# A change to a kernel

A Trainium2 kernel in raw Bass. Each change is traced through the code before it is run; then its result is given, and at the end why.

## The inputs

From the reference program:

~~~python
D_MODEL = 1024
BATCH = 1
SEQ = 128
DEPTH = 2
DEC_BATCH = 1
DEC_SEQ = 256
PAST_LEN = 128
GRID_W = 64
Q_BLOCK = 128
ROPE_BASE = 10000.0
NORM_EPS = 1e-6
DIFF_HEADS = 4
DIFF_QK_DIM = 32
DIFF_V_DIM = 2 * DIFF_QK_DIM
MLA_HEADS = 4
MLA_Q_RANK = 256
MLA_KV_RANK = 128
MLA_NOPE_DIM = 64
MLA_ROPE_DIM = 32
MLA_V_DIM = 64
GQA_HEADS = 8
GQA_KV_HEADS = 2
GQA_HEAD_DIM = 64
GQA_GROUP = GQA_HEADS // GQA_KV_HEADS
MIX_WIDTH = DIFF_HEADS * DIFF_V_DIM + MLA_HEADS * MLA_V_DIM + GQA_HEADS * GQA_HEAD_DIM
IN_SIZES = (DIFF_HEADS * 2 * DIFF_QK_DIM, DIFF_HEADS * 2 * DIFF_QK_DIM, DIFF_HEADS * DIFF_V_DIM,
            MLA_Q_RANK, MLA_KV_RANK, MLA_ROPE_DIM,
            GQA_HEADS * GQA_HEAD_DIM, GQA_KV_HEADS * GQA_HEAD_DIM, GQA_KV_HEADS * GQA_HEAD_DIM)
PEER_HEADS = 8
PEER_N_KEYS = 128
PEER_N_EXPERTS = PEER_N_KEYS * PEER_N_KEYS
PEER_KEY_DIM = 256
PEER_TOPK = 16
PEER_BLOCK = 128
kernel_name = "hybrid_diffusion_peer_trunk_step"
~~~

The reference program's inputs, by name, type and shape:

~~~text
x_prompt: float32 [1, 128, 1024]
x_sample: float32 [1, 256, 1024]
c: float32 [1, 1024]
cache_diff_k: float32 [1, 2, 128, 4, 2, 32]
cache_diff_v: float32 [1, 2, 128, 4, 64]
cache_mla_ckv: float32 [1, 2, 128, 128]
cache_mla_krope: float32 [1, 2, 128, 32]
cache_gqa_k: float32 [1, 2, 128, 2, 64]
cache_gqa_v: float32 [1, 2, 128, 2, 64]
c_ctx: float32 [1024]
w_mod: float32 [2, 1024, 6144]
b_mod: float32 [2, 6144]
w_in: float32 [2, 1024, 1952]
diff_lambda: float32 [2, 4, 32]
diff_subln_g: float32 [2, 64]
mla_q_norm_g: float32 [2, 256]
mla_kv_norm_g: float32 [2, 128]
mla_w_uq: float32 [2, 256, 384]
mla_w_ukv: float32 [2, 128, 512]
gqa_q_norm_g: float32 [2, 64]
gqa_k_norm_g: float32 [2, 64]
w_out: float32 [2, 1024, 1024]
ln1_g: float32 [2, 1024]
ln1_b: float32 [2, 1024]
ln2_g: float32 [2, 1024]
ln2_b: float32 [2, 1024]
peer_wq: float32 [2, 1024, 2048]
peer_keys: float32 [2, 8, 2, 128, 128]
peer_u: float32 [2, 16384, 1024]
peer_v: float32 [2, 16384, 1024]
~~~

## The kernel

This version passes the check below. Parts that the changes do not touch are left out, as marked.

~~~python
import itertools
import math
from contextlib import ExitStack
import concourse.bass as bass
from concourse import mybir
F32 = mybir.dt.float32
I32 = mybir.dt.int32
U32 = mybir.dt.uint32
ALU = mybir.AluOpType
ACT = mybir.ActivationFunctionType
X = mybir.AxisListType.X
P = 128
D = 1024
KT = D // P
L = 2
# ... lines 16 to 19 left out
N_EXP = 128 * 128
TOPK = 16
R_HEADS = 8
SLOTS = R_HEADS * TOPK
AQ, AK, AV, CQ, CKV, KR, GQ, GK, GV, WIN = 0, 256, 512, 768, 1024, 1152, 1184, 1696, 1824, 1952
# ... lines 25 to 30 left out
WQ_T = 8
MOD_T = 4
UQ_N = 384
# ... lines 34 to 56 stand in the diff
    return c / len(win_pieces(x[1], x[2])) if x[0] == "win" else c
PREP_PIECES = {"P": 2, "S": 4}
# ... lines 59 to 61 left out
def ln1_steps(l, s, b):
    return [("ln1", l, s, b, 0), ("h_t", l, s, b, 0)]
def win_pieces(l, s):
    return range(2) if (l, s) == (1, "S") else (len(BLOCKS[s]),)
def win_steps(l, s):
    if (l, s) == (1, "S"):
        return soon_steps(l, s)
    out = []
    for n in WIN_ORDER:
        out += [("win", l, s, n, j) for j in win_pieces(l, s)]
        if n == 4:
            out += [("prep", l, s, b, 0) for b in BLOCKS[s]]
        if n == 7:
            out += [("prep", l, s, b, i) for b in BLOCKS[s] for i in range(1, max(PREP_PIECES[s] - 1, 2))]
    if s == "S":
        out += [("prep", l, s, b, 3) for b in BLOCKS[s]]
    return out
# ... lines 79 to 83 left out
    out = [("win", l, s, WIN_ORDER[i], 1) for i in range(SOON)] + tiles(3)
    return out + preps(0) + tiles(4, 5) + preps(1) + tiles(6, 7) + preps(2, 3)
def key_steps(l, s):
    out = [("k_t", l, s, b, 0) for b in BLOCKS[s]]
    if s == "S":
        out += [("cache_t", l, s, 0, 0)]
    return out + [("kv_mla", l, s, 0, 0)]
def block_steps(l, s, b):
    out = [("q_t", l, s, b, 0), ("q_rope", l, s, b, 0), ("qm_t", l, s, b, 0)]
    out += [("heads", l, s, b, i) for i in range(MATS + HEAD_TURNS)]
    out += [("mix", l, s, b, 0), ("h_t", l, s, b, 1)]
    out += [("wout", l, s, b, n) for n in range(OUT_T)]
    out += [("ln_x", l, s, b, i) for i in range(3)] + [("ln_h", l, s, b, 0), ("h_t", l, s, b, 2)]
    for n in range(WQ_T + 1):
        out += [("route", l, s, b, n)]
        if n >= 2:
# ... lines 100 to 106 stand in the diff
    return [("mod", l, "", row, c) for row in rows_ for c in range(MOD_T)]
def fill(steps, fillers, after):
    out, todo, due = [], list(fillers), 0
    for x in steps:
        out.append(x)
        due += after.get(x[0], 0)
# ... lines 113 to 156 stand in the diff
    p, s1, s2 = ln1_steps(0, "P", 0), ln1_steps(0, "S", 1), ln1_steps(0, "S", 2)
    win = win_steps(0, "P")
    first = mod_steps(0, (1, 0))
    steps = [("cond", 0, "", 0, 0)] + first[:2] + p[:1] + first[2:] + [("madd", 0, "", 0, 0), ("cols", 0, "", 0, 0)] + p[1:]
# ... lines 161 to 167 stand in the diff
                  {"k_t": 1, "kv_mla": 1, "q_t": 1, "qm_t": 2, "heads": 0.45})
    steps += prompt[mix:project] + [("madd", 0, "", 0, 2), ("cols", 0, "", 0, 1)] + fill(prompt[project:norm], s1[1:] + s2[1:] + rest[2:4], {"ln_x": 2})
    steps += fill(prompt[norm:cut], rest[4:] + [("madd", 0, "", 0, 3), ("cols", 1, "", 0, 0)], {"route": 1, "topk": 0.5, "pick": 4})
# ... lines 171 to 194 stand in the diff
    st = {"P": 0, "S": 1}.get(s, int(b > 0))
    return tuple(16 * l + (2 * r + st if r < 6 else 6 + r) for r in
                 {("ln_x", 0): (2,), ("ln_x", 2): (6, 7), ("fin", 0): (5,), ("fin", 2): (8, 9)}.get((kind, e), ()))
def with_rows(steps):
    def after(i, x):
        kind, l, s, b, e = x
# ... lines 201 to 204 left out
    for i, x in enumerate(steps):
        for j in rows_wanted(x):
# ... lines 207 to 209 left out
            at = max([after(i, x)] + mods[-1:]) + 1
# ... lines 211 to 213 left out
    return [y for i, x in enumerate(steps) for y in put.get(i, []) + [x]]
STEPS = with_rows(plan())
# ... lines 216 to 222 stand in the diff
def banks_used(x):
    kind, l, s, i, e = x
    if early_mod(x):
        return 0, 0
    if kind == "heads":
# ... lines 228 to 246 stand in the diff
        return None
    if kind == "win" and i in WIN_ORDER[3:5]:
# ... lines 249 to 252 left out
def load_plan():
    at = list(enumerate(STEPS))
    steps_at = {x: i for i, x in at}
    tiles = []
    for i, (kind, l, s, b, e) in at:
        if kind == "mod" and not early_mod((kind, l, s, b, e)):
            tiles.append([("mod", l, MOD_T * b + e), i, i])
        if kind == "win" and e == win_pieces(l, s)[0]:
            tiles.append([("win", l, b), i, steps_at[kind, l, s, b, win_pieces(l, s)[-1]]])
# ... lines 262 to 273 left out
    for n, tile in enumerate(tiles):
        what, first, last = tile
        slot = spare_slot(what, first)
        if slot is None:
            slot, ring = ring % WRING, ring + 1
        turns[slot] = turns.get(slot, 0) + 1
        issue = 0
        if slot in used:
# ... lines 282 to 292 left out
def trunk_program(nc, t_in, t_out):
    with ExitStack() as ctx:
        def sb(name, shape, dt=F32):
            return ctx.enter_context(nc.sbuf_tensor(name, shape, dt))
        def ps(name, shape):
# ... lines 298 to 304 stand in the diff
        hT = sb("hT", [P, KT, 3 * P])
        wide = sb("wide", [P, 4096])
        tok = sb("tok", [P, D])
        tmp = sb("tmp", [P, 1280])
        area = sb("area", [P, AREA])
        cache = sb("cache", [P, CA_N])
        ident = sb("ident", [P, P])
# ... lines 312 to 322 left out
        sel = sb("sel", [P, 32])
        plus = sb("plus", [P, 8])
# ... lines 325 to 337 stand in the diff
        trb = ps("trb", [P, 512])
        ob = ps("ob", [P, 512])
        def cut(t, at, shape):
            n = int(math.prod(shape))
            v = t[:, at:at + n]
            if len(shape) == 2:
                v = v.rearrange("p (a b) -> p a b", b=shape[1])
            if len(shape) == 3:
                v = v.rearrange("p (a b c) -> p a b c", b=shape[1], c=shape[2])
            return v
# ... lines 348 to 355 stand in the diff
                out.append(cut(area, at, shape))
                at += int(math.prod(shape))
# ... lines 358 to 361 left out
                                                  (512,))
# ... lines 363 to 369 stand in the diff
        cond_e = area[0:2 * KT, L * P + P:L * P + 2 * P]
        t1, t2 = tmp[:, 0:640], tmp[:, 640:1280]
        tile_slots = [wt[:, i, :] for i in range(WRING)] + [area[:, KV + i * WIN:KV + (i + 1) * WIN] for i in range(2)]
# ... lines 373 to 386 stand in the diff
        cond_in = sem("cond_in")
        rows_used = sem("rows_used")
        mods_zero = sem("mods_zero")
# ... lines 390 to 396 stand in the diff
        x_in = sem("x_in")
        mm_full = sem("mm_full")
        mm_free = sem("mm_free")
        t_full = sem("t_full")
        t_free = sem("t_free")
# ... lines 402 to 413 left out
        gate_diff = sem("gate_diff")
# ... lines 415 to 428 stand in the diff
        y_ready = sem("y_ready")
# ... lines 430 to 432 left out
        def counter():
            seen = {}
            def count(name, n=1):
                seen[name] = seen.get(name, 0) + n
# ... lines 437 to 443 stand in the diff
            for dst, src in ((ident[:], t_in["ident"]), (cond_rows, t_in["cond"])):
                sp.dma_start(dst, src).then_inc(cond_in, 16)
            sp.dma_start(x[:, 0, :], t_in["x_prompt"]).then_inc(xp_in, 16)
            sp.wait_ge(mods_zero, 1)
            for ll in range(L):
                for st in range(2):
                    sp.dma_start(mods[16 * ll + st:16 * ll + 12:2, :], t_in["b_mod"][ll]).then_inc(mods_in, 16)
                sp.dma_start(mods[16 * ll + 12:16 * ll + 16, :], t_in["ln"][ll].rearrange("n c d -> (n c) d")
                             ).then_inc(mods_in, 16)
            sp.wait_ge(mod_full, 5)
            for i, (_, _, ring, n, what) in enumerate(loads):
                if ring == "tile":
                    to, free_at = tile_uses[n][3], tile_uses[n][5]
                    if free_at >= 0:
                        sp.wait_ge(mm_free, mm_after[free_at])
                    src = t_in["w_" + what[0]][what[1], what[2]]
                    sp.dma_start(tile_slots[to][:, 0:src.shape[-1]], src).then_inc(w_in_slot[to], 16)
                if i == WRING - 1:
                    for dst, src in ((x[:, 1, :], t_in["x_sample"][0:P, :]), (x[:, 2, :], t_in["x_sample"][P:2 * P, :])):
                        sp.dma_start(dst, src).then_inc(x_in, 16)
                if i == WRING + 1:
                    for dst, src in ((gain[:], t_in["gain"].partition_broadcast(P)),
                                     (dlam, t_in["dlam"].partition_broadcast(P)), (rope[:], t_in["rope"]),
                                     (iota[:], t_in["iota"])):
                        sp.dma_start(dst, src).then_inc(const_in, 16)
                if ring == "cache":
                    if n > 0:
                        end = max(i for i, y in enumerate(STEPS) if y[0] == "wout" and y[1] == n - 1 and y[3] == 2 and y[4] == 0)
                        sp.wait_ge(mm_free, mm_after[end])
                    sp.dma_start(cache[:], t_in["cache"][n]).then_inc(cache_in, 16)
            ys = 0
            for b, dst in ((0, t_out["y_prompt"]), (1, t_out["y_sample"][0:P, :]), (2, t_out["y_sample"][P:2 * P, :])):
                ys += 1
                sp.wait_ge(y_ready, ys)
                sp.dma_start(dst, x[:, b, :]).then_inc(y_stored, 16)
# ... lines 479 to 522 stand in the diff
            tile = sums = 0
# ... lines 524 to 529 left out
            def t_bank(u):
                if u >= 1:
                    pe.wait_ge(t_free, u)
                return trb
            def weights():
                nonlocal tile
                at_slot, turn = tile_uses[tile][3:5]
# ... lines 537 to 543 stand in the diff
                j = max(b - 1, 0)
                cols = slice(j * P, (j + 1) * P)
                if kind == "cond":
                    pe.wait_ge(cond_in, 32)
                    pe.wait_ge(cond_silu, 1)
                    pe.transpose(t_bank(t)[:, 0:16], cond_rows, ident[0:16, 0:16]).then_inc(t_full, 1)
                if kind == "mod":
                    k = n("mods") - 1
                    early = early_mod((kind, l, s, b, e))
                    if k == 0:
                        pe.wait_ge(t_free, 1)
                    if early:
                        if sums > 0:
                            pe.wait_ge(mods_summed, sums)
                        at_mod, turn = mod_place(k)
# ... lines 559 to 564 left out
                    at = 30 - 16 * l - 2 * b
# ... lines 566 to 705 left out
                    def values(m, kb):
                        own = kb < NB
                        src = proj(B[kb]) if own else cache
                        if m < 8:
                            c = (AV if own else CA_V) + 64 * (m // 2)
                        elif m < 12:
                            return vm[:, kb, 64 * (m - 8):64 * (m - 7)]
                        else:
                            c = (GV if own else CA_GV) + 64 * ((m - 12) // 4)
                        return src[:, c:c + 64]
# ... lines 716 to 731 left out
                if kind == "route":
# ... lines 733 to 745 left out
                    def scored():
                        use, w = at_wq[e - 1]
                        bank = mm_bank(at_s)
                        pe.wait_ge(mm_free, use + 1)
# ... lines 750 to 755 left out
                    if e < WQ_T:
# ... lines 757 to 800 stand in the diff
            def link(ins):
                ins.then_inc(a_seq, 1)
                act.wait_ge(a_seq, n("a_seq"))
# ... lines 804 to 823 stand in the diff
                j = max(b - 1, 0)
                cols = slice(j * P, (j + 1) * P)
                if kind == "cond":
                    bank = t_wait(t)
                    act.wait_ge(mods_zero, 2)
                    act.activation(csp[:, :, 30:32], bank[:, 0:16].rearrange("p (s c) -> p c s", s=2), ACT.Copy
                                   ).then_inc(t_free, 1)
                if (kind, l, s) == ("k_t", 0, "P"):
                    act.wait_ge(lam_dots, 2 * L)
                    act.activation(small[:, 8:8 + 2 * L], small[:, 0:2 * L], ACT.Exp).then_inc(lam_exp, 1)
# ... lines 834 to 848 left out
                if kind == "h_t" and e != 1:
# ... lines 850 to 852 left out
                    for half in range(2):
                        bank = t_wait(t + half)
                        for q in range(4):
                            kt = 4 * half + q
                            m = act.activation(hT[:, kt, b * P:(b + 1) * P], bank[:, q * P:(q + 1) * P], ACT.Identity,
                                               bias=c[:, kt, st:st + 1], scale=c[:, kt, 2 + st:3 + st])
# ... lines 859 to 936 left out
                if kind == "route":
# ... lines 938 to 947 left out
                    if e > 1:
# ... lines 949 to 977 stand in the diff
            n = counter()
            def link(ins):
                ins.then_inc(v_seq, 1)
                v.wait_ge(v_seq, n("v_seq"))
# ... lines 982 to 1039 left out
                link(v.tensor_tensor(p3, a, c, ALU.add))
            def row():
# ... lines 1042 to 1048 stand in the diff
            id4 = ident[:].rearrange("p (g c) -> p g c", g=4)
            link(v.tensor_tensor(sel[:], id4[:, 0], id4[:, 1], ALU.add))
# ... lines 1051 to 1060 left out
            v.wait_ge(mods_in, 16 * 3 * L)
# ... lines 1062 to 1072 left out
            def lambda_ends():
                v.wait_ge(lam_exp, 1)
                for l in range(L):
# ... lines 1076 to 1082 stand in the diff
                p = proj(b) if kind == "prep" else None
                full += banks_used((kind, l, s, b, e))[0] if kind != "heads" else 0
                if kind == "mod" and not early_mod((kind, l, s, b, e)):
# ... lines 1086 to 1090 left out
                    v.tensor_tensor(mods[:, cs_], mods[:, cs_], mmb[mm % 2][:, 0:256], ALU.add).then_inc(mod_added, 1)
                if kind == "mod" and early_mod((kind, l, s, b, e)):
                    n("early")
                if kind == "madd":
                    v.wait_ge(mod_full, n("early", 0))
# ... lines 1096 to 1202 left out
                if kind == "topk":
                    v.wait_ge(mm_free, at_scores[e] + 1)
                    halves = [(i, 2 * e + i, rs[:, e % 2, i, :]) for i in range(2)]
# ... lines 1206 to 1226 left out
                if kind == "pick":
                    i, nh = e % 2, R_HEADS // 2
# ... lines 1229 to 1236 stand in the diff
                        link(v.tensor_scalar(bit[:, sl], pairs, 4, None, ALU.logical_shift_right))
# ... lines 1238 to 1243 left out
                    link(v.tensor_tensor(eq, eq, i16f[:, h0:h0 + nh, i, :].unsqueeze(2).to_broadcast([P, nh, TOPK, 16]),
# ... lines 1245 to 1262 stand in the diff
                        link(v.reciprocal(sums, sums))
# ... lines 1264 to 1307 stand in the diff
                                                    op0=ALU.mult, op1=ALU.add))
                        moments(z)
                    if e == 2:
                        affine(x[:, b, :], z, row, row)
                        v.sem_inc(rows_used, 2)
                        if l == L - 1:
                            v.sem_inc(y_ready, 1)
# ... lines 1315 to 1317 left out
def _tiled(w, width):
    import numpy as np
    layers, rows, cols = w.shape
# ... lines 1321 to 1372 left out
    t_in = {k: nc.dram_tensor(f"in_{k}", v.shape, F32, kind="ExternalInput").ap() for k, v in arrays.items()}
# ... lines 1374 to 1381 left out
~~~

## The check

Each version is built for the chip and then run in the instruction-level simulator with its race detector on. The run must end, and the outputs must be finite and agree with the reference within bounds. A version can fail by a data race, a semaphore race, a deadlock, NaN or inf, wrong values, a read of memory that it has not written, or a refusal by the build. The simulator fills memory that was never written with NaN and refuses most reads of bytes that still belong to an earlier tile. The race detector takes semaphore waits and drains, with what follows from them, as order. Queue order serves between TensorE's matmuls and transposes, except in the row-tile case below; on another engine it does not order a compute instruction's write after an earlier compute instruction's read, whatever the distance. It also counts as data races, when nothing orders them, two engines on one PSUM bank and 32-partition quadrant, reads included; two matmuls from different row tiles of one tiling mode into one bank and quadrant; and two Pool instructions in which different Q7 cores both read or both write the same 16 partitions, the cores being counted from each operand's start partition. A wait on an engine's compute instruction covers its earlier compute instructions. Most reads of SBUF or PSUM bytes last written under another tensor's name are refused, padding included.

## Change 1, to the kernel above

~~~diff
--- before.py
+++ after.py
@@ -34,23 +34,27 @@
 UKV_N = 512
 MATS = 20
 SCALE = [32 ** -0.5] * 8 + [96 ** -0.5] * 4 + [64 ** -0.5] * 8
-RING = 15
+RING = 8
 WRING = 3
 HALF = SLOTS // 2
-PART = SLOTS // 4
-TOKS = P // PART
-STRIP = PART * PART // TOKS
+TOKS = 32
+PER = P // TOKS
+RUN = SLOTS // PER
+PAIR = 2
+PAIRS = SLOTS // PAIR
+CHAIN = 16
 GELU_C = (2 / math.pi) ** 0.5
+GELU_A = 0.044715
 RROWS = 2
 BLOCKS = {"P": (0,), "S": (1, 2)}
 KEYS = {"P": 1, "S": 3}
 KV = 3840
-AREA = KV + 4224
+AREA = KV + 3968
 def lambda_init(l):
     return 0.8 - 0.6 * math.exp(-0.3 * l)
 COST = {"mod": 2.8, "madd": 1.3, "cols": 1.5, "ln1": 5.5, "h_t": 2.5, "win": 6.8, "prep": (1.2, 7, 2.6, 3), "k_t": 2, "q_t": 4, "q_rope": 1.5,
         "qm_t": 1, "cache_t": 2, "kv_mla": 5, "heads": 2, "mix": 1, "wout": 3.6, "ln_x": (2.5, 5.2, 2.5),
-        "ln_h": 5.2, "route": 1.5, "topk": 4.7, "pick": (4.4, 6.5, 4.4, 6.5), "fin": (1.3, 6.5, 2.5), "idx_t": 1}
+        "ln_h": 5.2, "route": 1.5, "topk": 4.7, "pick": (4.4, 6.5, 4.4, 6.5), "fin": (1.3, 6.5, 2.5), "idx_t": 1, "out": 1}
 def cost_of(x):
     c = COST[x[0]]
     c = c[x[4]] if type(c) is tuple else c
@@ -100,7 +104,7 @@
             out += [("topk", l, s, b, n - 2)]
         if n - 2 == R_HEADS // 2 - 1:
             out += [("pick", l, s, b, i) for i in (0, 1)]
-        if n == WQ_T - 1:
+        if n == (R_HEADS // 2 + 1 if (l, b) == (0, 0) else WQ_T - 1):
             out += [("idx_t", l, s, b, 0)]
     return out + [("topk", l, s, b, R_HEADS - 1)] + [("pick", l, s, b, i) for i in (2, 3)] + [("idx_t", l, s, b, 1)]
 def mod_steps(l, rows_=range(6)):
@@ -113,44 +117,54 @@
         out += todo[:int(due)]
         todo, due = todo[int(due):], due % 1
     return out + todo
-BEHIND = 4
-LEAD = PART + 2 * BEHIND
-BLEND = "u" * LEAD + ("vvvv" + "uuuu") * ((SLOTS - LEAD) // 4) + "v" * (SLOTS - (SLOTS - LEAD))
-H_BACK = 96
-PACE = {"u": 0.5, "v": 1.0}
-def weave(l, b, side, beside=()):
+BEHIND = 1
+OUT_BEHIND = 3
+HALF_RUN = RUN // 2
+EARLY_RUNS = ((0, 0, HALF_RUN), (1, 0, HALF_RUN), (0, HALF_RUN, RUN), (1, HALF_RUN, RUN), (2, 0, RUN), (3, 0, RUN))
+RUNS = [EARLY_RUNS] + [tuple((c, 0, RUN) for c in range(PER))] * (3 * L - 1)
+ORDER = [[(c, m) for c, m0, m1 in runs for m in range(m0, m1)] for runs in RUNS]
+H_RUNS = list(itertools.accumulate((len(runs) for runs in RUNS), initial=0))
+def block_pairs(l, b):
+    runs = {}
+    at = 0
+    for n, (c, m0, m1) in enumerate(RUNS[3 * l + b]):
+        runs[at] = n
+        at += m1 - m0
     out = []
-    cost, done = sum(cost_of(x) for x in side if x not in beside), 0
-    count = {"u": 0, "v": 0}
-    acts_due = []
-    ahead = [0.0] + list(itertools.accumulate(PACE[kind] for kind in BLEND[4:]))
-    def gathers_to(n):
-        while sum(count.values()) < n:
-            at = sum(count.values())
-            kind = BLEND[at]
-            k = count[kind]
-            run = len(BLEND[at:n]) - len(BLEND[at:n].lstrip(kind))
-            if kind == "v":
-                run = -(-run // 4) * 4
-            run = min(run, k // PART * PART + PART - k)
-            if kind == "u" and acts_due:
-                run = min(run, acts_due[0] - k)
-            out.append((kind, l, "", b, (k, run)))
-            count[kind] += run
-            if acts_due and (count["u"] == acts_due[0] or kind == "v" and count["u"] == SLOTS):
-                out.append(("act", l, "", b, acts_due.pop() // PART - 1))
-            if kind == "u" and count[kind] % PART == 0:
-                out.append(("gelu", l, "", b, count[kind] // PART - 1))
-                acts_due.append(count[kind] + BEHIND)
-    gathers_to(4)
+    for p in range(PAIRS + BEHIND):
+        k = PAIR * p
+        now = []
+        if p < PAIRS:
+            if k in runs:
+                now.append(("h_b", l, "", b, runs[k]))
+            now.append(("u", l, "", b, k))
+        if p >= BEHIND:
+            now.append(("v", l, "", b, k - PAIR * BEHIND))
+        if k == (PER - 1) * RUN + PAIR * OUT_BEHIND:
+            now.append(("out", l, "", b, 0))
+        out.append(now)
+    return out
+def weave(l, b, side):
+    pairs = block_pairs(l, b)
+    out, at = [], 0
+    cost, done = sum(cost_of(x) for x in side), 0
+    searched = ("idx_t", l, "P" if b == 0 else "S", b, 1)
+    def pairs_to(n):
+        nonlocal at
+        if searched in side and searched not in out:
+            n = min(n, RUN // PAIR)
+        while at < n:
+            out.extend(pairs[at])
+            at += 1
+    pairs_to(1)
     for x in side:
         out.append(x)
-        done += 0 if x in beside else cost_of(x)
-        gathers_to(4 + sum(w <= ahead[-1] * done / cost + 1e-6 for w in ahead[1:]))
-    gathers_to(2 * SLOTS)
+        done += cost_of(x)
+        pairs_to(1 + int((PAIRS - 1) * done / cost + 1e-6))
+    pairs_to(len(pairs))
     return out
 def fins(l, b):
-    return [("fin", l, "", b, i) for i in range(3)]
+    return [("out", l, "", b, 1)] + [("fin", l, "", b, i) for i in range(3)]
 def early_mod(x):
     return x[0] == "mod" and (x[1] == 0 or x[3] < 4)
 def plan():
@@ -161,7 +175,7 @@
     steps += win[:1] + s1[:1] + win[1:2] + s2[:1] + win[2:]
     prompt = key_steps(0, "P") + block_steps(0, "P", 0)
     mix, norm = prompt.index(("mix", 0, "P", 0, 0)), prompt.index(("ln_h", 0, "P", 0, 0))
-    cut = prompt.index(("pick", 0, "P", 0, 1)) + 1
+    cut = prompt.index(("idx_t", 0, "P", 0, 0)) + 1
     project = prompt.index(("wout", 0, "P", 0, OUT_T - 1)) + 1
     rest = mod_steps(0, (5,)) + mod_steps(1, range(4))
     steps += fill(prompt[:mix], mod_steps(0, (2,)) + [("madd", 0, "", 0, 1)] + mod_steps(0, (3, 4)) + rest[:2],
@@ -171,24 +185,14 @@
     sample = win_steps(0, "S")
     project = [x for x in sample if x[0] == "win"]
     search = fill(prompt[cut:], project, {"topk": 1, "pick": 2})
-    steps += weave(0, 0, search + [x for x in sample if x[0] != "win"] + key_steps(0, "S") + block_steps(0, "S", 1), project)
+    steps += weave(0, 0, search + [x for x in sample if x[0] != "win"] + key_steps(0, "S") + block_steps(0, "S", 1))
     steps += weave(0, 1, fins(0, 0) + block_steps(0, "S", 2) + mod_steps(1, (4, 5)) + [("cols", 1, "", 0, 1)])
     steps += weave(0, 2, fins(0, 1) + ln1_steps(1, "P", 0) + win_steps(1, "P") + ln1_steps(1, "S", 1) + key_steps(1, "P") + block_steps(1, "P", 0))
     soon = [("win", 1, "S", n, 0) for n in WIN_ORDER[:SOON]]
-    steps += weave(1, 0, fins(0, 2)[:1] + soon + fins(0, 2)[1:] + ln1_steps(1, "S", 2) + win_steps(1, "S") + key_steps(1, "S")
-                   + block_steps(1, "S", 1), soon)
+    steps += weave(1, 0, fins(0, 2)[:2] + soon + fins(0, 2)[2:] + ln1_steps(1, "S", 2) + win_steps(1, "S") + key_steps(1, "S")
+                   + block_steps(1, "S", 1))
     steps += weave(1, 1, fins(1, 0) + block_steps(1, "S", 2))
     steps += weave(1, 2, fins(1, 1)) + fins(1, 2)
-    return with_h(steps)
-def with_h(steps):
-    for i in range(3 * L):
-        l, b = divmod(i, 3)
-        at = next(j for j, x in enumerate(steps) if x[0] == "h_t" and x[1] == l and x[3:] == (b, 2))
-        if i > 0:
-            was = divmod(i - 1, 3)
-            at = max(at, next(j for j, x in enumerate(steps) if x[0] == "v" and (x[1], x[3]) == was and x[4][0] >= H_BACK))
-        assert at < steps.index(("u", l, "", b, (0, 4)))
-        steps = steps[:at + 1] + [("h_b", l, "", b, 0)] + steps[at + 1:]
     return steps
 def rows_wanted(x):
     kind, l, s, b, e = x
@@ -216,7 +220,6 @@
 MODS = [x for x in STEPS if x[0] == "mod"]
 EARLY = sum(early_mod(x) for x in MODS)
 SUMS = sum(x[0] == "madd" for x in STEPS)
-MOD_RING = RING // 2
 assert all(early_mod(x) for x in MODS[:EARLY])
 def route_banks(e, mm):
     return (mm + 1, mm) if e == 1 else (mm, mm + (e < WQ_T))
@@ -228,19 +231,14 @@
         return int(e < MATS), int(2 <= e < MATS + 2)
     if kind == "route":
         return (e < WQ_T) + (e > 0), 0
-    return {"idx_t": (0, 1), "act": (0, 1), "cond": (0, 1), "mod": (1, 0), "cols": (1, 0), "row": (2, 0), "h_t": (0, 2), "k_t": (0, 2), "q_t": (1, 2), "qm_t": (0, 1),
+    return {"cond": (0, 1), "mod": (1, 0), "cols": (1, 0), "row": (2, 0), "h_t": (0, 2), "k_t": (0, 2), "q_t": (1, 2), "qm_t": (0, 1),
             "cache_t": (0, 2), "kv_mla": (4 + KEYS.get(s, 0), 0), "win": (1, 0), "wout": (1, 0)}.get(kind, (0, 0))
 def walk():
-    mm = t = slot = 0
+    mm = t = 0
     for x in STEPS:
-        yield x, mm, t, slot
+        yield x, mm, t
         a, b = banks_used(x)
         mm, t = mm + a, t + b
-        if x[0] in "uv":
-            slot += x[4][1]
-GATHERS = [(x[0], (3 * x[1] + x[3]) * SLOTS + x[4][0] + i) for x in STEPS if x[0] in "uv" for i in range(x[4][1])]
-def column(i):
-    return i // PART * PART + i % 4 * (PART // 4) + i % PART // 4
 def spare_slot(what, first):
     kind, l, i = what
     if l > 0 or first > STEPS.index(("topk", 0, "P", 0, R_HEADS - 1)):
@@ -298,7 +296,7 @@
             return ctx.enter_context(nc.psum_tensor(name, shape, F32))
         def sem(name):
             return ctx.enter_context(nc.semaphore(name))
-        expert = sb("expert", [P, RING, D])
+        expert = sb("expert", [P, RING, 2 * D])
         wt = sb("wt", [P, WRING, WT])
         rows = sb("rows", [P, RROWS, D])
         x = sb("x", [P, 3, D])
@@ -325,13 +323,16 @@
         i16 = sb("i16", [P, 16, TOPK], U32)
         bi = sb("bi", [P, R_HEADS, TOPK], U32)
         bit = sb("bit", [P, SLOTS], U32)
-        eidx = sb("eidx", [P, 2, SLOTS], I32)
-        gate = sb("gate", [P, 2, SLOTS])
-        eidx_t = sb("eidx_t", [P, 2, P], I32)
-        dots = sb("dots", [P, SLOTS])
-        acts = sb("acts", [P, 2, TOKS, PART])
-        gelu = sb("gelu", [P, 2, PART])
-        strip = sb("strip", [P, 2, 4, STRIP])
+        gate = sb("gate", [P, SLOTS])
+        gate_t = sb("gate_t", [P, 2, SLOTS])
+        eidx_t = sb("eidx_t", [P, 2, SLOTS], I32)
+        dots = sb("dots", [P, CHAIN])
+        square = sb("square", [P, CHAIN])
+        cubic = sb("cubic", [P, CHAIN])
+        gated = sb("gated", [P, CHAIN])
+        tanh = sb("tanh", [P, CHAIN])
+        weight = sb("weight", [P, CHAIN])
+        strip = sb("strip", [P, RING, TOKS])
         acc = ps("acc", [P, D])
         mmb = [ps(f"mmb{i}", [P, 512]) for i in range(2)]
         hb = ps("hb", [P, D])
@@ -348,8 +349,6 @@
         def proj(b):
             j = max(b - 1, 0)
             return wide[:, j * WIN:(j + 1) * WIN]
-        def part(l, b):
-            return (3 * l + b) % 2
         def views(first, last, *shapes):
             out, at = [], first
             for shape in shapes:
@@ -363,7 +362,6 @@
         qT, rs, rep, cand, cand2, eq, v16, i16f, best, bf, e1 = views(
             KV, AREA, (2, 2, P), (2, 2, P), (2, P), (16, 16), (256,), (4, TOPK, 16), (16, TOPK), (R_HEADS, 2, TOPK),
             (R_HEADS, TOPK), (SLOTS,), (SLOTS,))
-        e1_each = cut(area, KV + 3712, (TOKS * SLOTS,))
         e2 = cand2[:, 0:SLOTS]
         dlam = cut(area, 0, (L, P))
         cond_rows = area[0:2 * KT, L * P:L * P + P]
@@ -373,14 +371,9 @@
         tile_slots += [area[:, 0:WT]]
         first_norm = {1: wide[:, WIN:WIN + D], 2: wide[:, WIN + D:WIN + 2 * D]}
         def mod_place(k):
-            if k <= MOD_RING:
-                return k, 1
-            return (k - 1 - MOD_RING) % MOD_RING, (k - 1 - MOD_RING) // MOD_RING + 2
+            return k % RING, k // RING + 1
         def mod_slot(k):
-            i = mod_place(k)[0]
-            if i == MOD_RING:
-                return wide[:, 2048:4096]
-            return expert[:, 2 * i:2 * i + 2, :].rearrange("p a d -> p (a d)")
+            return expert[:, mod_place(k)[0], :]
         const_in = sem("const_in")
         cache_in = sem("cache_in")
         w_in_slot = [sem(f"w_in_slot{i}") for i in range(WRING + 3)]
@@ -390,7 +383,7 @@
         mods_in = sem("mods_in")
         mod_full = sem("mod_full")
         mod_added = sem("mod_added")
-        mod_landed = [sem(f"mod_landed{i}") for i in range(MOD_RING + 1)]
+        mod_landed = [sem(f"mod_landed{i}") for i in range(RING)]
         first_ready = sem("first_ready")
         mods_summed = sem("mods_summed")
         xp_in = sem("xp_in")
@@ -415,14 +408,13 @@
         gate_exp = sem("gate_exp")
         topk_done = sem("topk_done")
         idx_ready = sem("idx_ready")
+        gates_ready = sem("gates_ready")
+        idx_placed = sem("idx_placed")
+        gates_placed = sem("gates_placed")
         landed = [sem(f"landed{i}") for i in range(RING)]
         h_placed = sem("h_placed")
         dot_ready = sem("dot_ready")
-        tanh_in = sem("tanh_in")
-        tanh_out = sem("tanh_out")
-        act_ready = sem("act_ready")
-        strip_zero = sem("strip_zero")
-        strip_part = sem("strip_part")
+        cubic_ready = sem("cubic_ready")
         strip_ready = sem("strip_ready")
         slot_done = sem("slot_done")
         acc_read = sem("acc_read")
@@ -437,7 +429,7 @@
                 return seen[name]
             return count
         loads, tile_uses = load_plan()
-        mm_after = [mm + banks_used(x)[0] for x, mm, _, _ in walk()]
+        mm_after = [mm + banks_used(x)[0] for x, mm, _ in walk()]
         block = ctx.enter_context(nc.Block())
         @block.sync
         def _(sp):
@@ -479,44 +471,26 @@
             sp.wait_ge(y_stored, 16 * ys)
         @block.gpsimd
         def _(pool):
-            table = t_in["experts"].rearrange("e (h d) -> (e h) d", h=2)
             pool.memset(mods[:], 0.0).then_inc(mods_zero, 1)
             for k, (_, l, _, row, c) in enumerate(MODS[:EARLY]):
-                if k == MOD_RING + 1:
+                if k == RING:
                     pool.wait_ge(mm_free, mm_after[tile_uses[WRING + 1][2]])
-                if k > MOD_RING:
-                    was = next(i for i in range(k - 1, -1, -1) if mod_place(i)[0] == mod_place(k)[0])
-                    pool.wait_ge(mod_full, was + 1)
+                if k >= RING:
+                    pool.wait_ge(mod_full, k - RING + 1)
                 pool.dma_start(mod_slot(k), t_in["w_mod"][l, MOD_T * row + c]).then_inc(mod_landed[mod_place(k)[0]], 16)
                 if k == 1:
                     pool.memset(csp[:], 0.0).then_inc(mods_zero, 1)
-                if k == MOD_RING:
-                    pool.memset(strip[:], 0.0).then_inc(strip_zero, 1)
             pool.wait_ge(mod_full, EARLY)
-            halves = 0
-            at_idx = {}
-            for (kind, l, s, b, e), mm, t, slot in walk():
-                if kind == "idx_t":
-                    at_idx[l, b, e] = t
-                if kind not in "uv":
-                    continue
-                k0, n = e
-                for k in range(k0, k0 + n):
-                    g = slot + k - k0
-                    if kind == "u" and k % HALF == 0:
-                        halves += 1
-                        pool.wait_ge(idx_ready, halves)
-                    if kind == "v" and k % HALF == 0:
-                        pool.wait_ge(t_free, at_idx[l, b, k // HALF] + 1)
-                    if g >= RING:
-                        was, i = GATHERS[g - RING]
-                        pool.wait_ge(dot_ready if was == "u" else slot_done, i + 1)
-                    if kind == "u":
-                        at = eidx[:, part(l, b), k:k + 1]
-                    else:
-                        at = eidx_t[:, part(l, b), column(k):column(k) + 1]
-                    pool.indirect_dma_start(expert[:, g % RING, :], None, table, bass.IndirectOffsetOnAxis(at, 0)
-                                            ).then_inc(landed[g % RING], 16)
+            for g in range(3 * L * SLOTS):
+                i, k = divmod(g, SLOTS)
+                chunk, m = ORDER[i][k]
+                if chunk == 0 and m % HALF_RUN == 0:
+                    pool.wait_ge(idx_placed, 2 * i + m // HALF_RUN + 1)
+                if g >= RING:
+                    pool.wait_ge(slot_done, g - RING + 1)
+                pool.indirect_dma_start(expert[:, g % RING, :], None, t_in["experts"],
+                                        bass.IndirectOffsetOnAxis(eidx_t[:, i % 2, RUN * chunk + m:RUN * chunk + m + 1], 0)
+                                        ).then_inc(landed[g % RING], 16)
         @block.tensor
         def _(pe):
             n = counter()
@@ -537,7 +511,7 @@
                 pe.wait_ge(w_in_slot[at_slot], 16 * turn)
                 tile += 1
                 return tile_slots[at_slot]
-            for (kind, l, s, b, e), mm, t, slot in walk():
+            for (kind, l, s, b, e), mm, t in walk():
                 B = BLOCKS.get(s, ())
                 NB, KB = len(B), KEYS.get(s, 0)
                 K = KB * P
@@ -757,44 +731,35 @@
                         queries()
                     if e > 1:
                         scored()
-                if kind == "idx_t":
-                    pe.wait_ge(idx_ready, 2 * (3 * l + b) + e + 1)
-                    bank = t_bank(t)
-                    for q in range(2):
-                        c = (2 * e + q) * P
-                        m = pe.transpose(bank[:, q * P:(q + 1) * P], e1_each[:, c:c + P], ident[:])
-                    m.then_inc(t_full, 1)
-                if kind == "act":
-                    pe.wait_ge(act_ready, 4 * (3 * l + b) + e + 1)
-                    pe.transpose(t_bank(t)[:, 0:P], acts[:, e % 2].rearrange("p i c -> p (i c)"), ident[:]
-                                 ).then_inc(t_full, 1)
                 if kind == "h_b":
-                    pe.wait_ge(t_free, t)
-                    if 3 * l + b > 0:
-                        pe.wait_ge(dot_ready, SLOTS * (3 * l + b))
+                    runs = RUNS[3 * l + b]
+                    chunk = runs[e][0]
+                    before = SLOTS * (3 * l + b) + sum(m1 - m0 for _, m0, m1 in runs[:e])
+                    if e == 0:
+                        pe.wait_ge(t_free, t)
+                    if before > 0:
+                        pe.wait_ge(dot_ready, before)
                     for kt in range(KT):
-                        pe.transpose(hb[:, kt * P:(kt + 1) * P], hT[:, kt, b * P:(b + 1) * P], ident[:]).then_inc(h_placed, 1)
+                        for c in range(PER):
+                            m = pe.matmul(hb[TOKS * c:TOKS * (c + 1), kt * P:(kt + 1) * P],
+                                             hT[:, kt, b * P + TOKS * chunk:b * P + TOKS * (chunk + 1)], ident[:], start=True, stop=True)
+                    m.then_inc(h_placed, 1)
                 if kind == "v":
-                    k0, cnt = e
-                    for k in range(k0, k0 + cnt, 4):
-                        g = slot + k - k0
-                        q, c = k // PART, k % PART // 4
-                        if k == 0 and 3 * l + b > 0:
-                            pe.wait_ge(acc_read, 3 * l + b)
-                        if k == 0 and 3 * l + b == 0:
-                            pe.wait_ge(mods_summed, SUMS)
-                        if k % PART == 0:
-                            pe.wait_ge(strip_ready, 4 * (3 * l + b) + q + 1)
-                        at = 32 * c
-                        for half, i in itertools.product(range(2), range(4)):
-                            cs = slice(half * 512, half * 512 + 512)
-                            if half == 0:
-                                pe.wait_ge(landed[(g + i) % RING], 16 * ((g + i) // RING + 1))
-                            m = pe.matmul(acc[32 * i:32 * i + 32, cs], strip[:, q % 2, i, at:at + 32],
-                                          expert[:, (g + i) % RING, cs], start=k < 4, stop=False,
+                    i = 3 * l + b
+                    chunk, m0 = ORDER[i][e]
+                    if e == 0 and i == 0:
+                        pe.wait_ge(mods_summed, SUMS)
+                    if m0 == 0 and chunk < 2 and i > 0:
+                        pe.wait_ge(acc_read, 2 * (i - 1) + chunk + 1)
+                    pe.wait_ge(strip_ready, PAIRS * i + e // PAIR + 1)
+                    at = chunk % 2 * 512 + chunk // 2 * 256
+                    for k in range(e, e + PAIR):
+                        r = (SLOTS * i + k) % RING
+                        for c in range(PER):
+                            m = pe.matmul(acc[TOKS * c:TOKS * (c + 1), at:at + 256], strip[:, r, :],
+                                          expert[:, r, D + 256 * c:D + 256 * (c + 1)], start=m0 + k - e == 0, stop=False,
                                           skip_group_check=True)
-                            if half == 1:
-                                m.then_inc(slot_done, 1)
+                        m.then_inc(slot_done, 1)
         @block.scalar
         def _(act):
             n = counter()
@@ -804,20 +769,13 @@
             def mm_copy(dst, src_of, u):
                 act.wait_ge(mm_full, n("mm_full"))
                 act.activation(dst, src_of(mmb[u % 2]), ACT.Copy).then_inc(mm_free, 1)
-            def weigh(src, buf):
-                for q in range(TOKS):
-                    rows_ = slice(PART * q, PART * q + PART)
-                    act.activation(strip[rows_, buf, :, q:STRIP:32 + TOKS],
-                                   src[rows_, q:P:TOKS].rearrange("p (i c) -> p i c", i=4), ACT.Copy).then_inc(strip_part, 1)
-                act.wait_ge(strip_part, n("strip_part", TOKS))
-                act.sem_inc(strip_ready, 1)
             def t_wait(u):
                 act.wait_ge(t_full, n("t_full"))
                 return trb
             at_cols = {}
             act.wait_ge(cond_in, 32)
             act.activation(cond_e, cond_rows, ACT.Exp, scale=-1.0).then_inc(cond_exp, 1)
-            for (kind, l, s, b, e), mm, t, slot in walk():
+            for (kind, l, s, b, e), mm, t in walk():
                 B = BLOCKS.get(s, ())
                 NB, KB = len(B), KEYS.get(s, 0)
                 K = KB * P
@@ -949,29 +907,43 @@
                         scored()
                 if kind == "pick" and e % 2 == 1:
                     act.wait_ge(gate_diff, n("gate"))
-                    half = gate[:, part(l, b), e // 2 * SLOTS // 2:(e // 2 + 1) * SLOTS // 2]
+                    half = gate[:, e // 2 * HALF:(e // 2 + 1) * HALF]
                     act.activation(half, half, ACT.Exp).then_inc(gate_exp, 1)
                 if kind == "idx_t":
-                    if e == 0 and 3 * l + b >= 2:
-                        act.wait_ge(slot_done, SLOTS * (3 * l + b - 1))
-                    bank = t_wait(t)
-                    for q in range(TOKS):
-                        rows_ = slice(PART * q, PART * q + PART)
-                        m = act.activation(eidx_t[rows_, part(l, b), HALF * e:HALF * e + HALF],
-                                           bank[rows_, q:2 * P:TOKS], ACT.Copy, bias=1.0)
-                    m.then_inc(t_free, 1)
-                if kind == "gelu":
-                    act.wait_ge(tanh_in, 4 * (3 * l + b) + e + 1)
-                    act.activation(gelu[:, 1, :], gelu[:, 0, :], ACT.Tanh).then_inc(tanh_out, 1)
-                if kind == "act":
-                    use = 4 * (3 * l + b) + e
-                    bank = t_wait(t)
-                    if use == 0:
-                        act.wait_ge(strip_zero, 1)
-                    if use >= 2:
-                        act.wait_ge(slot_done, PART * (use - 1))
-                    weigh(bank, e % 2)
-                    act.sem_inc(t_free, 1)
+                    i, turn = 3 * l + b, HALF // PER
+                    if e == 0 and i >= 2:
+                        act.wait_ge(slot_done, SLOTS * (i - 1))
+                    def spread(dst, src):
+                        for chunk, c in itertools.product(range(PER), range(PER)):
+                            m = act.activation(dst[TOKS * c:TOKS * (c + 1), i % 2, RUN * chunk + turn * e:RUN * chunk + turn * (e + 1)],
+                                               src[TOKS * chunk:TOKS * (chunk + 1), HALF * e + turn * c:HALF * e + turn * (c + 1)],
+                                               ACT.Copy)
+                        return m
+                    act.wait_ge(idx_ready, 2 * i + e + 1)
+                    spread(eidx_t, e1).then_inc(idx_placed, 1)
+                    act.wait_ge(gates_ready, 2 * i + e + 1)
+                    spread(gate_t, gate).then_inc(gates_placed, 1)
+                if kind == "u":
+                    g = SLOTS * (3 * l + b) + e
+                    act.wait_ge(cubic_ready, g // PAIR + 1)
+                    cs = slice(g % CHAIN, g % CHAIN + PAIR)
+                    link(act.activation(tanh[:, cs], cubic[:, cs], ACT.Tanh, scale=GELU_A * GELU_C))
+                    for q in range(PAIR):
+                        c = slice(g % CHAIN + q, g % CHAIN + q + 1)
+                        m = act.activation(weight[:, c], tanh[:, c], ACT.Identity, bias=gated[:, c], scale=gated[:, c])
+                    link(m)
+                    for q in range(PAIR):
+                        c = slice(g % CHAIN + q, g % CHAIN + q + 1)
+                        m = act.activation(strip[:, (g + q) % RING, :], sel[:], ACT.Copy, scale=weight[:, c])
+                    m.then_inc(strip_ready, 1)
+                if kind == "out":
+                    done = SLOTS * (3 * l + b + 1) - (RUN if e == 0 else 0)
+                    act.wait_ge(slot_done, done)
+                    for chunk, c in itertools.product((e, e + 2), range(PER)):
+                        at = e * 512 + chunk // 2 * 256
+                        m = act.activation(tmp[TOKS * chunk:TOKS * (chunk + 1), 256 * c:256 * (c + 1)],
+                                           acc[TOKS * c:TOKS * (c + 1), at:at + 256], ACT.Copy)
+                    m.then_inc(acc_read, 1)
             act.wait_ge(kv_stored, n("kv_out", 0))
         @block.vector
         def _(v):
@@ -1042,7 +1014,6 @@
                 k = n("row") - 1
                 v.wait_ge(mm_free, at_row[k] + 2)
                 return rows[:, k % RROWS, :]
-            at_idx_t = at_act_t = None
             at_win = {}
             at_row = []
             v.wait_ge(cond_in, 32)
@@ -1076,7 +1047,7 @@
                     link(v.tensor_scalar(neglam[:, l:l + 1], small[:, 9 + 2 * l:10 + 2 * l],
                                          small[:, 8 + 2 * l:9 + 2 * l], -lambda_init(l), ALU.subtract, ALU.add))
             full = 0
-            for (kind, l, s, b, e), mm, t, slot in walk():
+            for (kind, l, s, b, e), mm, t in walk():
                 B = BLOCKS.get(s, ())
                 NB, KB = len(B), KEYS.get(s, 0)
                 K = KB * P
@@ -1229,8 +1200,8 @@
                     h0 = e // 2 * nh
                     sl = slice(h0 * TOPK, (h0 + nh) * TOPK)
                     pairs = bi[:, h0:h0 + nh, :].rearrange("p h k -> p (h k)")
-                    if e == 0 and at_idx_t is not None:
-                        v.wait_ge(t_free, at_idx_t + 1)
+                    if e == 0 and 3 * l + b > 0:
+                        v.wait_ge(gates_placed, 2 * (3 * l + b))
                     if i == 0:
                         v.tensor_copy(i16f[:, h0:h0 + nh],
                                       i16[:, 2 * h0:2 * (h0 + nh), :].rearrange("p (h c) k -> p h c k", c=2))
@@ -1245,18 +1216,13 @@
                                          ALU.mult))
                     link(v.tensor_reduce((e1, e2)[i][:, sl], eq.rearrange("p h k i -> p (h k) i"), X, ALU.add))
                     if i == 1:
-                        g3 = gate[:, part(l, b), sl].rearrange("p (h k) -> p h k", h=nh)
+                        g3 = gate[:, sl].rearrange("p (h k) -> p h k", h=nh)
                         top = best[:, h0:h0 + nh]
                         v.tensor_tensor(g3, top, top[:, :, 0:1].to_broadcast([P, nh, TOPK]), ALU.subtract
                                         ).then_inc(gate_diff, 1)
-                        link(v.tensor_scalar(e1[:, sl], e1[:, sl], 256.0, float(2 * l * N_EXP), ALU.mult, ALU.add))
-                        link(v.scalar_tensor_tensor(out=e1[:, sl], in0=e2[:, sl], scalar=2.0, in1=e1[:, sl],
-                                                    op0=ALU.mult, op1=ALU.add))
-                        link(v.tensor_copy(eidx[:, part(l, b), sl], e1[:, sl]))
-                        for q in range(2):
-                            c = h0 * TOPK + PART * q
-                            v.tensor_copy(e1_each[:, TOKS * c:TOKS * (c + PART)].rearrange("p (i c) -> p i c", i=TOKS),
-                                          e1[:, c:c + PART].unsqueeze(1).to_broadcast([P, TOKS, PART]))
+                        link(v.tensor_scalar(e1[:, sl], e1[:, sl], 128.0, float(l * N_EXP), ALU.mult, ALU.add))
+                        link(v.tensor_tensor(e1[:, sl], e1[:, sl], e2[:, sl], ALU.add))
+                        v.sem_inc(idx_ready, 1)
                         sums = small[:, 54:54 + nh]
                         v.wait_ge(gate_exp, n("gate"))
                         link(v.tensor_reduce(sums, g3, X, ALU.add))
@@ -1264,44 +1230,32 @@
                         link(v.scalar_tensor_tensor(out=g3, in0=g3, scalar=0.5,
                                                     in1=sums.unsqueeze(2).to_broadcast([P, nh, TOPK]),
                                                     op0=ALU.mult, op1=ALU.mult))
-                        v.sem_inc(idx_ready, 1)
+                        v.sem_inc(gates_ready, 1)
                 if kind == "u":
-                    k0, cnt = e
-                    if k0 == 0:
-                        v.wait_ge(h_placed, KT * (3 * l + b + 1))
-                    for k in range(k0, k0 + cnt):
-                        g = slot + k - k0
-                        r = g % RING
+                    i = 3 * l + b
+                    chunk, m0 = ORDER[i][e]
+                    run = [n for n, (c, a, _) in enumerate(RUNS[i]) if (c, a) == (chunk, m0)]
+                    if run:
+                        v.wait_ge(h_placed, H_RUNS[i] + run[0] + 1)
+                    if chunk == 0 and m0 % HALF_RUN == 0:
+                        v.wait_ge(gates_placed, 2 * i + m0 // HALF_RUN + 1)
+                    g0 = SLOTS * i + e
+                    for g in range(g0, g0 + PAIR):
+                        r, c = g % RING, g % CHAIN
                         v.wait_ge(landed[r], 16 * (g // RING + 1))
-                        v.tensor_tensor_reduce(expert[:, r, :], expert[:, r, :], hb[:], 1.0, 0.0,
-                                               ALU.mult, ALU.add, dots[:, k:k + 1]).then_inc(dot_ready, 1)
-                if kind in ("gelu", "act"):
-                    use = 4 * (3 * l + b) + e
-                    sl = slice(e * PART, (e + 1) * PART)
-                    xs, poly, th = dots[:, sl], gelu[:, 0, :], gelu[:, 1, :]
-                if kind == "gelu":
-                    v.wait_ge(dot_ready, SLOTS * (3 * l + b) + PART * (e + 1))
-                    link(v.tensor_tensor(poly, xs, xs, ALU.mult))
-                    link(v.tensor_scalar(poly, poly, 0.044715 * GELU_C, GELU_C, ALU.mult, ALU.add))
-                    v.tensor_tensor(poly, poly, xs, ALU.mult).then_inc(tanh_in, 1)
-                if kind == "act":
-                    if at_act_t is not None:
-                        v.wait_ge(t_free, at_act_t + 1)
-                    at_act_t = t
-                    v.wait_ge(tanh_out, use + 1)
-                    link(v.scalar_tensor_tensor(out=th, in0=th, scalar=1.0, in1=xs, op0=ALU.add, op1=ALU.mult))
-                    v.tensor_tensor(acts[:, e % 2], th.unsqueeze(1).to_broadcast([P, TOKS, PART]),
-                                    gate[:, part(l, b), sl].unsqueeze(1).to_broadcast([P, TOKS, PART]), ALU.mult
-                                    ).then_inc(act_ready, 1)
-                if kind == "idx_t" and e == 1:
-                    at_idx_t = t
+                        v.tensor_tensor_reduce(expert[:, r, 0:D], expert[:, r, 0:D], hb[:], 1.0, 0.0,
+                                               ALU.mult, ALU.add, dots[:, c:c + 1]).then_inc(dot_ready, 1)
+                    cs = slice(g0 % CHAIN, g0 % CHAIN + PAIR)
+                    v.wait_ge(dot_ready, g0 + PAIR)
+                    v.tensor_tensor(square[:, cs], dots[:, cs], dots[:, cs], ALU.mult)
+                    link(v.tensor_tensor(gated[:, cs], dots[:, cs], gate_t[:, i % 2, RUN * chunk + m0:RUN * chunk + m0 + PAIR], ALU.mult))
+                    v.scalar_tensor_tensor(out=cubic[:, cs], in0=square[:, cs], scalar=1.0 / GELU_A, in1=dots[:, cs],
+                                           op0=ALU.add, op1=ALU.mult).then_inc(cubic_ready, 1)
                 if kind == "fin":
                     z = tmp[:, 0:D]
                     if e == 0:
-                        r = row()
-                        v.wait_ge(slot_done, SLOTS * (3 * l + b + 1))
-                        v.tensor_tensor(z, acc[:], r, ALU.mult).then_inc(acc_read, 1)
-                        v.wait_ge(acc_read, n("acc"))
+                        v.wait_ge(acc_read, 2 * (3 * l + b) + 2)
+                        link(v.tensor_tensor(z, z, row(), ALU.mult))
                         v.sem_inc(rows_used, 1)
                     if e == 1:
                         link(v.scalar_tensor_tensor(out=z, in0=x[:, b, :], scalar=ALPHA, in1=z,
~~~

### Trace

1. The hunks, in order.
- Constants: RING 15→8, TOKS 32, PER 4, RUN 32, PAIR 2, CHAIN 16; AREA becomes KV+3968.
- `idx_t` e=0 moves to n=5 for block (0,0). `weave` is rewritten, `block_pairs` and `out` steps are added, `with_h` goes.
- `banks_used` and `walk` drop `idx_t`, `act` and slots.
- Buffers: expert slots hold 2·D; gate is single; `gate_t`, `eidx_t`, `square`, `cubic`, `gated`, `tanh`, `weight` and a new strip appear.
- Mods use an 8-deep ring, and Pool gathers run over `ORDER`.
- PE: `h_b` by matmul per run, `v` in four column tiles. ACT: `spread`, tanh, strip, `out` into tmp. Vector: pick, `u`, and `fin` reading tmp.

2. Space. Expert goes from 60 to 64 KiB per partition. Strip falls from 2·4·256 floats (8 KiB) to 256 floats (1 KiB), and area loses 1 KiB. The net is a shrink. The search views sum to 3712 floats and two WIN slots need 3904, both below 3968.

3. Mod ring. k=0..7 fill slots 0..7; k=8 waits `mod_full` ≥ 1 and takes slot 0, turn 2. Only the first eight mods are needed before the projections whose `mm_free` k=8 awaits, so no cycle forms. Each slot is [P, 2048]. Gathers wait `mod_full` ≥ EARLY. The PE lines that use `mod_place` are partly left out.

4. Index placement. `e1` becomes 128·e1+e2+l·16384, a row of the full 2048-wide table. `spread` copies source rows 32·chunk, columns 64e+16c.., to rows 32c, columns 32·chunk+16e... Partition 32c+t thus holds token 32·chunk+t. All starts are multiples of 32. Values stay below 32768, exact in fp32 before the int32 write. Pool for i=0 waits `idx_placed` 1 at k=0 and 2 at k=32, where `EARLY_RUNS` returns to chunk 0, m=16. The first 32 gathers use only half 0. `weave` caps pairs at 16 until `searched` is out, so pair 16 follows idx_t e=1. No deadlock there.

5. Reuse of `eidx_t` and `gate_t`. Is block i-2 still being gathered? ACT waits `slot_done` ≥ SLOTS·(i-1), which follows all of that block's gathers and dots. Single-buffered `gate` and `e1`: Vector waits `gates_placed` ≥ 2(3l+b) at pick e=0, and that increment follows both spreads. Closed.

6. `h_b`. Each matmul gives hT chunk transposed times identity, [32,128], into quadrant c. hb then holds the chunk's 32 tokens four times. Run e waits `dot_ready` ≥ all dots before it; one `h_placed` per run matches `H_RUNS[i] + run + 1` (i=0: 1..6; i=1: 7..10). Later runs now read hT in the middle of the weave. Does a side step rewrite block b of hT? weave(0,0) writes block 1, weave(0,2) writes blocks 0 and 1, weave(1,0) writes 2 and 1, weave(0,1) and (1,1) write 2. None writes its own b. An ACT write in a later weave follows `t_full` from later PE work, and PE matmuls complete in order.

7. Ring dependencies for pair g, g+1. Vector waits `landed`; Pool issued g after `slot_done` ≥ g-7, thus after the matmuls of g-8, thus after the ACT strip of g-8. So the rewrite of strip slot g%8 follows the PE's read, and `cubic`/`gated` column g%16 follows ACT's read of g-16. On Vector, `dot_ready` ≥ g0+2 precedes the reads of dots, and the link after `gated` covers `square`. The next pair's waits cover the cubic instruction's reads long before column reuse. On ACT, tanh and weight are each linked; the next tanh link orders old weight reads. `sel` is built by Vector before the loop, and `cubic_ready` covers it.

8. Arithmetic. (x²+1/A)·x times A·C is C(x+A·x³). Weight is tanh·gated+gated, with gated = x·gate and the 0.5 already in gate. This is the tanh GELU. Strip = sel·weight sums four partition groups per token.

9. Accumulation. Offsets are chunk 0 bank 0 low, chunk 1 bank 1 low, chunk 2 bank 0 high, chunk 3 bank 1 high. The Trainium skill (PSUM) states that a starting matmul clears the written bits of the whole bank and quadrant. Does chunk 2's start hurt chunk 0? Chunk 0 is finished by k=64 in both orders, and only bits are cleared. Early chunks 0 and 1, interleaved, lie in different banks. Start is true only at m=0, once in each quadrant.

10. `out`. e=0 waits `slot_done` ≥ 128(i+1)-32 and reads bank 0, while PE can write only chunk 3 in bank 1. The next block's chunk 0 waits `acc_read` ≥ 2i+1, and chunk 1 waits one more. No two engines meet in a bank. Each read takes acc rows 32c to tmp columns 256c, rows 32·chunk. Together e=0 and e=1 fill [128,1024] of tmp before `fin` waits 2i+2.

11. Does a side step use tmp between `out` e=0 and `fin`? The step stands at pair 51, emitted once side work reaches 51/63 = 81% of cost. After ln_h a block has about 75 cost left (9 routes, 8 topks, picks, idx). In weave(0,0), by estimate, about 291 in total, ln_h ends near 74%; weave(0,2) near 70%, weave(1,0) near 72%, the others earlier. Routing, top-k, picks, `idx_t`, late mods and `cols` follow, and tmp is not among their printed operands; part of topk is left out. In weave(1,2), costs 1, 1.3, 6.5, 2.5: after fin 1, 1+int(49.06)=50 pairs, so pair 51 follows fin 2. ACT's order after Vector's last use of tmp comes from `cubic_ready` of the `u` step just before `out`.

12. Step order as a cycle check. `u` at k needs `v` through k-8; `v` at k needs its own `u`; `h_b` needs earlier dots; `v` of chunk 1 needs `out` e=1, the first side step. Every dependence points to an earlier step.

13. Forecast. No fault follows from the printed lines. The riskiest new access is ACT's early write of tmp in `out` e=0; the 81% position and the `cubic_ready` wait of the preceding `u` close it. Some doubt remains over left-out users of tmp and area. A pass is expected.

Verdict before the run: it passes the check (chance of passing: 77 in 100).

### Result

The version passed the check. It also gave the right result on a Trainium2 chip.

## Why change 1 passed

A near version deadlocked:

~~~text
DeadlockException: Deadlock detected!
simulate(): machine quiescent with 43 timeline(s) still parked — deadlock:
  core 0 I-112: parked on SemWait { wait: SyncWait { sync_type: semaphore, id: 127, ant_name: Some("mm_free"), wait_mode: sem_ge_imm, wait_value: Some(60), wait_reg: None }, receive_overhead_ns: 0 }
  core 0 I-12110: parked on SemWait { wait: SyncWait { sync_type: semaphore, id: 159, ant_name: Some("cubic_ready"), wait_mode: sem_ge_imm, wait_value: Some(1), wait_reg: None }, receive_overhead_ns: 8 }
[cut]
~~~

From that version to this one (the hunks that bear on the fault; 7 others are left out):

~~~diff
--- before.py
+++ after.py
@@ -105,5 +105,5 @@
         if n - 2 == R_HEADS // 2 - 1:
             out += [("pick", l, s, b, i) for i in (0, 1)]
-        if n == WQ_T - 1:
+        if n == (R_HEADS // 2 + 1 if (l, b) == (0, 0) else WQ_T - 1):
             out += [("idx_t", l, s, b, 0)]
     return out + [("topk", l, s, b, R_HEADS - 1)] + [("pick", l, s, b, i) for i in (2, 3)] + [("idx_t", l, s, b, 1)]
@@ -120,5 +120,15 @@
 BEHIND = 1
 OUT_BEHIND = 3
+HALF_RUN = RUN // 2
+EARLY_RUNS = ((0, 0, HALF_RUN), (1, 0, HALF_RUN), (0, HALF_RUN, RUN), (1, HALF_RUN, RUN), (2, 0, RUN), (3, 0, RUN))
+RUNS = [EARLY_RUNS] + [tuple((c, 0, RUN) for c in range(PER))] * (3 * L - 1)
+ORDER = [[(c, m) for c, m0, m1 in runs for m in range(m0, m1)] for runs in RUNS]
+H_RUNS = list(itertools.accumulate((len(runs) for runs in RUNS), initial=0))
 def block_pairs(l, b):
+    runs = {}
+    at = 0
+    for n, (c, m0, m1) in enumerate(RUNS[3 * l + b]):
+        runs[at] = n
+        at += m1 - m0
     out = []
     for p in range(PAIRS + BEHIND):
@@ -135,10 +145,13 @@
         out.append(now)
     return out
-def weave(l, b, side, beside=()):
+def weave(l, b, side):
     pairs = block_pairs(l, b)
     out, at = [], 0
-    cost, done = sum(cost_of(x) for x in side if x not in beside), 0
+    cost, done = sum(cost_of(x) for x in side), 0
+    searched = ("idx_t", l, "P" if b == 0 else "S", b, 1)
     def pairs_to(n):
         nonlocal at
+        if searched in side and searched not in out:
+            n = min(n, RUN // PAIR)
         while at < n:
             out.extend(pairs[at])
@@ -163,5 +176,5 @@
     prompt = key_steps(0, "P") + block_steps(0, "P", 0)
     mix, norm = prompt.index(("mix", 0, "P", 0, 0)), prompt.index(("ln_h", 0, "P", 0, 0))
-    cut = prompt.index(("pick", 0, "P", 0, 1)) + 1
+    cut = prompt.index(("idx_t", 0, "P", 0, 0)) + 1
     project = prompt.index(("wout", 0, "P", 0, OUT_T - 1)) + 1
     rest = mod_steps(0, (5,)) + mod_steps(1, range(4))
@@ -471,10 +484,11 @@
             for g in range(3 * L * SLOTS):
                 i, k = divmod(g, SLOTS)
-                if k == 0 or k == HALF // PER:
-                    pool.wait_ge(idx_placed, 2 * i + (k > 0) + 1)
+                chunk, m = ORDER[i][k]
+                if chunk == 0 and m % HALF_RUN == 0:
+                    pool.wait_ge(idx_placed, 2 * i + m // HALF_RUN + 1)
                 if g >= RING:
                     pool.wait_ge(slot_done, g - RING + 1)
                 pool.indirect_dma_start(expert[:, g % RING, :], None, t_in["experts"],
-                                        bass.IndirectOffsetOnAxis(eidx_t[:, i % 2, k:k + 1], 0)
+                                        bass.IndirectOffsetOnAxis(eidx_t[:, i % 2, RUN * chunk + m:RUN * chunk + m + 1], 0)
                                         ).then_inc(landed[g % RING], 16)
         @block.tensor
@@ -741,5 +758,5 @@
                         for c in range(PER):
                             m = pe.matmul(acc[TOKS * c:TOKS * (c + 1), at:at + 256], strip[:, r, :],
-                                          expert[:, r, D + 256 * c:D + 256 * (c + 1)], start=k % RUN == 0, stop=False,
+                                          expert[:, r, D + 256 * c:D + 256 * (c + 1)], start=m0 + k - e == 0, stop=False,
                                           skip_group_check=True)
                         m.then_inc(slot_done, 1)
~~~

The easiest place to break was the first pair of `weave(0, 0)`. `pairs_to(1)` emits `u` at k=0 before any side step. On Vector, that `u` waits `gates_placed` ≥ 1, an increment which ACT makes only in `idx_t` e=0. ACT's own `u` waits `cubic_ready` ≥ 1, which Vector's `u` gives.

In the near version `idx_t` e=0 stood at `n == WQ_T - 1`, and `cut` ended after `("pick", 0, "P", 0, 1)`. ACT therefore met `u` first. I-12110 is parked on `cubic_ready` 1, as this cycle predicts. The I-112 wait on `mm_free` 60 is likely downstream; the cut message does not name its engine.

Here `idx_t` e=0 follows pick 1 at n=5, and `cut = prompt.index(("idx_t", 0, "P", 0, 0)) + 1` puts it before the weave.

Half 1 is guarded too. `EARLY_RUNS` spends pairs 0 to 15 (k=0 to 31) on half 0, and `n = min(n, RUN // PAIR)` holds pair 16 until `idx_t` e=1 is out. Removing that cap alone is not run.

The deciding rule, from the code: PE, ACT and Vector each walk one step list in order, so the step giving a count must not come after the step that waits on it if the engine that gives it first has to wait, directly or through another engine, for the one that waits.

The trace in hindsight. The forecast was right. Step 4 came nearest to the point, with the count of 32 half-0 gathers and the cap of 16 pairs. It closed half 1 but never placed `idx_t` e=0 before the very first `u`, which is where the near version stopped; step 1 had noted only the move.

Step 12 claims "Every dependence points to an earlier step", yet its list leaves out `gates_placed` and `idx_placed`. Apart from waits within one step the claim is true, but the list does not prove it.

Step 1 has one slip: it lists `eidx_t` among the buffers that appear, but the old version already had it at the same size, and it is `eidx` that goes. Nothing in the forecast rests on this. Step 11 rests on estimated cost shares and on left-out users of `tmp`. Step 3 rests partly on left-out PE lines. The pass settles those doubts for the simulator, and the chip gave the right result.

To carry over. When a step order interleaves a producer chain with its consumers, check the very first consumer emitted, before any side step, against the step on the same in-order engine that feeds it through another engine; then check each later half the same way.
